# A change to a kernel

A Trainium2 kernel in Tile. Each change is traced through the code before it is run; then its result is given, and at the end why.

## The inputs

From the reference program:

~~~python
D_MODEL = 1024
BATCH = 1
SEQ = 512
DEPTH = 2
RW_HEADS = 8
RW_HEAD_DIM = 64
RW_WIDTH = RW_HEADS * RW_HEAD_DIM
RW_DECAY_RANK = 64
RW_ICLR_RANK = 64
RW_GATE_RANK = 128
RW_COLS = 3 * RW_WIDTH + RW_DECAY_RANK + RW_ICLR_RANK + RW_GATE_RANK
RW_GN_EPS = 64e-5
RET_HEADS = 4
RET_QK_DIM = 64
RET_V_DIM = 128
RET_QK_WIDTH = RET_HEADS * RET_QK_DIM
RET_V_WIDTH = RET_HEADS * RET_V_DIM
RET_COLS = 2 * RET_QK_WIDTH + 2 * RET_V_WIDTH
RET_CHUNK = 128
ROPE_BASE = 10000.0
SG_GROUPS = 4
SG_CHUNK = 128
SG_WIDTH = 512
SG_GROUP_DIM = SG_WIDTH // SG_GROUPS
SG_COLS = 2 * SG_WIDTH
N_BRANCH = 3
BRANCH_WIDTH = 512
GATE_COLS = N_BRANCH * D_MODEL
IN_COLS = RW_COLS + RET_COLS + SG_COLS + GATE_COLS
D_FF = 2816
CONV_WIDTH = 3
EPS = 1e-6
kernel_name = "hybrid_rwkv7_retention_sgu_gated_merge"
~~~

The reference program's inputs, by name, type and shape:

~~~text
x: float32 [1, 512, 1024]
norm1_g: float32 [2, 1024]
w_in: float32 [2, 1024, 7424]
rw_mu: float32 [2, 1792]
rw_w0: float32 [2, 512]
rw_w_up: float32 [2, 64, 512]
rw_a0: float32 [2, 512]
rw_a_up: float32 [2, 64, 512]
rw_g_up: float32 [2, 128, 512]
rw_k_k: float32 [2, 512]
rw_k_a: float32 [2, 512]
rw_r_k: float32 [2, 8, 64]
rw_lnx_g: float32 [2, 8, 64]
rw_lnx_b: float32 [2, 8, 64]
sg_ln_g: float32 [2, 512]
sg_ln_b: float32 [2, 512]
sg_w_s: float32 [2, 4, 128, 128]
sg_b: float32 [2, 4, 128]
w_branch: float32 [2, 3, 512, 1024]
w_out: float32 [2, 1024, 1024]
norm2_g: float32 [2, 1024]
ffn_w_up: float32 [2, 1024, 5632]
ffn_conv_w: float32 [2, 3, 5632]
ffn_conv_b: float32 [2, 5632]
ffn_w_down: float32 [2, 2816, 1024]
final_g: float32 [1024]
~~~

## The kernel

This version passes the check below. Parts that the changes do not touch are left out, as marked.

~~~python
import math
from contextlib import ExitStack, nullcontext, suppress
import numpy as np
import concourse.bass as bass
from concourse import mybir
F32 = mybir.dt.float32
F32R = mybir.dt.float32r
AF = mybir.ActivationFunctionType
ALU = mybir.AluOpType
AX = mybir.AxisListType
ADD, SUB, MUL, POW, MAX = ALU.add, ALU.subtract, ALU.mult, ALU.pow, ALU.max
L = 2
D = 1024
S = 512
NC = 4
NFF = 22
DFF = 2816
RWC, RETC, SGC = 1792, 1536, 1024
NU, NR, NFP = 31, 16, 39
FILL = (33, 3, 1)
NRAW = 3
AHEAD = {None: 2, "r": 3, "f": 3, "u": 5}
EXP_HALF = math.exp(-0.5)
PC = {}
# ... lines 25 to 29 left out
NPC = _o
CC = {}
# ... lines 32 to 35 left out
NCC = _o
class Emit:
    def __init__(self, ctx, tc, a, plan=None):
# ... lines 39 to 42 left out
        tp = lambda n, b, **k: ctx.enter_context(tc.tile_pool(name=n, bufs=b, **k))
# ... lines 44 to 51 left out
        self.cnt = 0
    def nm(self, s):
        self.cnt += 1
        return f"{s}_{self.cnt}"
    def u(self, shape=(128, 512), dt=F32, n="u"):
        return self.up.tile(list(shape), dt, name=self.nm(n), tag="u")
    def acc(self, shape=(128, 512)):
        return self.pa.tile(list(shape), F32, name=self.nm("acc"), tag="acc")
    def sm(self, shape=(128, 512)):
        return self.ps.tile(list(shape), F32, name=self.nm("sm"), tag="sm")
    def small(self, shape, n="s", bufs=None):
        kw = {} if bufs is None else {"bufs": bufs}
        return self.sp.tile(list(shape), F32, name=self.nm(n), tag=n, **kw)
    def rw(self, shape, n, bufs):
        return self.rwp.tile(list(shape), F32, name=self.nm(n), tag=n, bufs=bufs)
    def r(self, shape=(128, 512), dt=F32, n="r"):
        return self.rg.tile(list(shape), dt, name=self.nm(n), tag="r")
    def unit(self, name, l, i, c0, n=512):
        at = len(self.used)
# ... lines 71 to 84 left out
    def kept(self, i):
        if self.keep:
            self.tc.keep_in_program_order(i)
    def load(self, u):
        name, l, i, c0, n, _ = u
        raw = self.wp.tile([128, 512], F32, name=self.nm("wr"), tag="wr", bufs=NRAW)
        with self.tc.high_priority():
            self.kept(self.nc.sync.dma_start(raw[:, :n], self.a[name][l, i][:, c0:c0 + n]))
        self.raws.append(raw)
        self.nraw += 1
    def part(self, u):
        raw, n, pool = self.raws.pop(0), u[4], u[5]
        if pool is None:
            hi, lo = [self.wp.tile([128, 512], F32R, name=self.nm(t), tag=t, bufs=3) for t in ("wh", "wl")]
        else:
            hi, lo = [{"f": self.f, "r": self.r, "u": self.u}[pool](dt=F32R, n=t) for t in ("sh", "sl")]
        with self.tc.high_priority() if pool is None else nullcontext():
            self.kept(self.nc.scalar.copy(hi[:, :n], raw[:, :n]))
            self.kept(self.nc.vector.tensor_tensor(lo[:, :n], raw[:, :n], hi[:, :n], op=SUB))
        self.parts.append((hi, lo))
        self.npart += 1
    def split(self, src, al=None):
        al = al or self.u
        hi, lo = al(dt=F32R, n="hi"), al(dt=F32R, n="lo")
        self.nc.scalar.copy(hi, src)
        self.nc.vector.tensor_tensor(lo, src, hi, op=SUB)
        return hi, lo
    def mm3(self, ps, w, x, start, stop):
        (wh, wl), (xh, xl) = w, x
        def mm(*x, **y):
            i = self.nc.tensor.matmul(*x, **y)
            if self.pin:
                self.tc.keep_in_program_order(i)
        mm(ps, wh, xl, start=start, stop=False)
        mm(ps, wh, xh, start=False, stop=False)
        mm(ps, wl, xh, start=False, stop=stop)
    def matF(self, ps, w, xs):
        for _ in self.matFg(ps, w, xs):
            pass
    def matFg(self, ps, w, xs):
        K = len(xs)
        for k0 in range(0, K, 4):
            nk = min(4, K - k0)
            hi, lo = self.unit(*w[:3], w[3] + k0 * 128, nk * 128)
            for j in range(nk):
                k = k0 + j
                sl = slice(j * 128, j * 128 + 128)
                self.mm3(ps, (hi[:, sl], lo[:, sl]), xs[k], k == 0, k == K - 1)
            yield
    def colF(self, l, idx):
        ps = self.acc()
        self.matF(ps, ("wall", l, idx, 0), self.h)
        return ps
    def supK(self, l, idx):
        pss = [self.acc() for _ in range(NC)]
        for k in range(8):
            w = self.unit("wall", l, idx + k // 2, k % 2 * 512)
            xh, xl = self.h[k]
            for c in range(NC):
                cs = slice(c * 128, c * 128 + 128)
                self.mm3(pss[c], (xh[:, cs], xl[:, cs]), w, k == 0, k == 7)
            if k < 7:
                yield
        return pss
    def supT(self, l, idx):
        w = [self.unit("wall", l, idx + k // 2, k % 2 * 512) for k in range(8)]
        for c in range(NC):
            ps = self.acc()
            for k in range(8):
                (wh, wl), (xh, xl) = w[k], self.h[k]
                xh, xl = xh[:, c * 128:c * 128 + 128], xl[:, c * 128:c * 128 + 128]
                self.mm3(ps, (xh, xl), (wh, wl), k == 0, k == 7)
            yield c, ps
    def norm_z(self, st, xj, gname):
        g = self.p(gname, len(st["z"]))
        hi, lo = self.u(dt=F32R, n="hi"), self.u(dt=F32R, n="lo")
        self.kept(self.nc.scalar.activation(hi, xj, AF.Copy, scale=g))
        self.kept(self.nc.vector.scalar_tensor_tensor(lo, xj, g, hi, op0=MUL, op1=SUB))
        st["z"].append((hi, lo))
    def norm_sq(self, st, xj):
        sq = self.u(n="sq")
        self.kept(self.nc.scalar.activation(sq, xj, AF.Square))
        if st["acc"] is not None:
            self.kept(self.nc.vector.tensor_tensor(sq, st["acc"], sq, op=ADD))
        st["acc"] = sq
    def norm_new(self):
        return {"z": [], "acc": None}
    def norm_stats(self, st):
        nc = self.nc
        pt = self.sm((128, 4))
        for c in range(NC):
            self.tc.keep_in_program_order(nc.tensor.matmul(pt[:, c:c + 1], st["acc"][:, c * 128:c * 128 + 128], self.c("ones")[:, 0:1], start=True, stop=True))
        ms = self.small((128, 4), "ms")
        nc.vector.tensor_scalar(ms, pt, 1.0 / D, 1e-6, op0=MUL, op1=ADD)
        self.rsT = self.small((128, 4), "rs")
        nc.gpsimd.tensor_tensor(self.rsT, ms, self.c("mhalf")[:, 0:4], op=POW)
    def norm_rows(self):
        pb = self.sm()
        for c in range(NC):
            self.tc.keep_in_program_order(self.nc.tensor.transpose(pb[:, c * 128:c * 128 + 128], self.rsT[:, c:c + 1].to_broadcast([128, 128]), self.c("ident")))
        self.rsF = self.small((128, 512), "rsF", bufs=1)
        self.nc.scalar.copy(self.rsF, pb)
    def firstF(self, l, ids, st, at):
        self.h = st["z"]
        pss = [self.acc() for _ in ids]
        gs = [self.matFg(ps, ("wall", l, i, 0), self.h) for ps, i in zip(pss, ids)]
        self.pin = True
        for i, g in enumerate(gs + gs):
            if i == at[0]:
# ... lines 194 to 196 left out
            next(g)
        self.pin = False
        return pss
    def c(self, n):
        i = list(CC).index(n)
        end = list(CC.values())[i + 1] if i + 1 < len(CC) else NCC
        return self.con[:, CC[n]:end]
    def p(self, n, j):
        return self.pc[:, PC[n] + j:PC[n] + j + 1]
    def run(self):
        nc, tc, a, V = self.nc, self.tc, self.a, self.nc.vector
        self.con = self.cp.tile([128, NCC], F32, name="con")
        self.rst = self.cp.tile([128, 512], F32, name="rst")
        self.bonesR = self.cp.tile([128, 128], F32R, name="bonesR")
        self.ones = self.cp.tile([128, 128], F32, name="ones")
        V.memset(self.rst, 1.0)
        V.memset(self.ones, 1.0)
        nc.scalar.copy(self.small((128, 1), "ms"), self.rst[:, 0:1])
        wu = self.acc()
        for i in range(6):
            nc.tensor.matmul(wu[:, 0:256], self.rst[:, 0:128], self.rst[:, 256:512], start=True, stop=True)
        self.load_pc(0)
        st = self.norm_new()
        xs = [self.u(n="x") for _ in range(8)]
        self.keep = True
        with tc.high_priority():
            for j in range(8):
                tc.keep_in_program_order((nc.scalar if j in (1, 3) else nc.sync).dma_start(xs[j], a["xT"][:, j, :]))
                if self.plan and j in (0, 2, 3):
                    self.load(self.plan[self.nraw])
        for step in "z0 w z1 z2 w z3 w z4 z5 w z6 z7 w s0 s1 s2 w s3 s4 s5 s6 s7".split():
            if step == "w":
                if self.plan:
                    if self.nraw == self.npart:
                        self.load(self.plan[self.nraw])
                    self.part(self.plan[self.npart])
            elif step[0] == "z":
                self.norm_z(st, xs[int(step[1])], "n1")
            else:
                self.norm_sq(st, xs[int(step[1])])
        self.keep = False
        tc.keep_in_program_order(nc.scalar.dma_start(self.con, a["con"]))
        xd = [a["xT"][:, j, :] for j in range(8)]
        for l in range(L):
# ... lines 241 to 250 left out
    def load_pc(self, l):
        self.pc = self.sp.tile([128, NPC], F32, name=self.nm("pc"), tag="pc")
        self.tc.keep_in_program_order(self.nc.scalar.dma_start(self.pc, self.a["pcols"][l]))
    def mixer(self, l, nst):
        self.pool = None
        with self.tc.tile_pool(name=f"rw{l}", bufs=1) as rp:
            self.rwp = rp
            self.filler = self.fillers(l)
            st = self.rwkv(l, nst)
        for _ in self.filler:
            pass
        self.rp = self.tc.tile_pool(name=f"ff{l}", bufs=NFP)
# ... lines 263 to 277 left out
        for step in "S S 0 0 R U S 0 R 0 U S 0 0 R 0 0 R 2 2 Y 2 1 2 1 2 1 2 1 2 1 2 1 1 1".split():
            if step == "S":
                ysg.append(self.sgu_out(len(ysg)))
            elif step == "R":
                self.ret_chunk(next(chunk))
            elif step == "U":
                next(rest), next(rest)
            elif step == "Y":
                yret = self.ret_out()
            elif step == "0":
                mg.append(self.merge(l, 0, len(mg), yrw))
            elif step == "2":
                mg[m2] = self.merge(l, 2, m2, ysg, mg[m2])
                m2 += 1
# ... lines 292 to 294 left out
    def fillers(self, l):
        yield from self.gates(l)
        yield from self.ret_proj(l)
        self.ug = []
        yield from self.sgu_u(l, range(2))
    def gates(self, l):
        self.gd = {}
        for br in range(3):
            for m in range(8):
# ... lines 304 to 311 left out
                d = self.dp.tile([128, 512], F32, name=self.nm("gd"))
                self.nc.scalar.dma_start(d, t)
                self.gd[br, m] = d
                yield
    def fill(self, n, pin=False):
        self.pin = pin
        for _ in range(n):
            next(self.filler, None)
        self.pin = False
    def f(self, shape=(128, 512), dt=F32, n="a"):
        return self.fp.tile(list(shape), dt, name=self.nm(n), tag="a")
    def rwkv(self, l, nst):
        nc, V, A, a = self.nc, self.nc.vector, self.nc.scalar, self.a
        T, P = nc.tensor, nc.gpsimd
        q8 = lambda t: t.rearrange("p (c t) -> p c t", t=64)
        pcol = lambda n, w: self.pc[:, PC[n]:PC[n] + w]
        omu = self.small((128, 14), "omu", bufs=1)
        V.tensor_scalar(omu, pcol("mu", 14), -1.0, 1.0, op0=MUL, op1=ADD)
        haw = self.small((128, 8), "haw")
        V.tensor_scalar(haw, pcol("a0", 8), 0.5, None, op0=MUL)
        hka = self.small((128, 4), "hka")
        V.tensor_scalar(hka, pcol("ka", 4), 0.5, None, op0=MUL)
        oka = self.small((128, 4), "oka")
        V.tensor_scalar(oka, pcol("ka", 4), -0.5, 1.0, op0=MUL, op1=ADD)
        nkk = self.small((128, 4), "nkk")
        V.tensor_scalar(nkk, pcol("kk", 4), -0.5, None, op0=MUL)
        n2, nw = self.small((128, 32), "n2"), self.small((128, 4, 4, 2), "nw")
        wua = self.u(n="wua")
        self.tc.keep_in_program_order(nc.scalar.dma_start(wua, a["wua"][l]))
        Wh, Wl = self.split(wua)
        ids, at = ((12, 4, 0), (3, 4)) if l else ((12, 4, 0, 8), (6, 7))
        ready = dict(zip(ids, self.firstF(l, ids, nst, at)))
        def col(m):
            ps = ready.pop(m) if m in ready else self.colF(l, m)
            p = self.r(n="rwp")
            V.tensor_tensor(p, ps, self.rsF, op=MUL)
            t = self.r(n="rwc")
            A.activation(t, p, AF.Identity, scale=omu[:, m:m + 1])
            V.scalar_tensor_tensor(t[:, 1:], p[:, :511], self.p("mu", m), t[:, 1:], op0=MUL, op1=ADD)
            return t
        wa = col(12)
        A.activation(wa[0:64, :], wa[0:64, :], AF.Tanh)
        Xh, Xl = self.split(wa)
        GB = self.rwp.tile([128, 32, 128], F32, name=self.nm("GB"))
        F = self.rwp.tile([128, 4, 8], F32, name=self.nm("F"))
        ub = self.rwp.tile([128, 4, 2, 64], F32, name=self.nm("UB"))
        nc.gpsimd.memset(ub, 0.0)
        hv = [slice(0, 64), slice(64, 128)]
        AG, BK, Vf, bv = [], [], [], []
        kc, rc = [], []
        def cols3(m):
            kc.append(col(4 + m))
            rc.append(col(m))
            Vf.append(col(8 + m))
        def prep(m):
            k, r, v = kc[m], rc[m], Vf[m]
            ms = slice(m * 128, m * 128 + 128)
            pL, pA = self.sm(), self.sm()
            for i in range(3):
                w, x = (Wh, Wh, Wl)[i], (Xl, Xh, Xh)[i]
                for ks, o in ((slice(64, 128), pA), (slice(0, 64), pL)):
                    T.matmul(o, w[ks, ms], x[ks, :], start=i == 0, stop=i == 2)
            ag = self.rw((128, 2, 8, 128), "ag", 4)
            bk = self.rw((128, 8, 2, 64), "bk", 4)
            t1, t2, t3 = [self.rw((128, 2, 512), "cs", 3) for _ in range(3)]
            ld = t1[:, 0, :]
            cx = t1.rearrange("p a t -> p (a t)")[:, 504:1024].rearrange("p (c t) -> p c t", t=65)
            ci, tha = t2[:, 0, :], t2[:, 1, :]
            kkn = t3[:, 0, :]
            A.activation(kkn, k, AF.Square, scale=self.p("kk", m))
            pn = self.sm((128, 4, 2))
            for i in range(4):
                T.matmul(pn[:, i, :], kkn[:, i * 128:i * 128 + 128], self.c("bones2"), start=True, stop=True)
            V.tensor_scalar(nw[:, m], pn, 1e-24, None, op0=MAX)
            A.activation(ld, pL, AF.Tanh, scale=0.5, bias=haw[:, 4 + m:5 + m])
            V.tensor_scalar(ld, ld, -0.5 * EXP_HALF, -0.5 * EXP_HALF, op0=MUL, op1=ADD)
            V.tensor_tensor_scan(ci, self.rst, ld, 0.0, op0=MUL, op1=ADD)
            V.tensor_tensor(cx[:, :, 1:65], q8(ci), q8(ci)[:, :, 31:32].to_broadcast([128, 8, 64]), op=SUB)
            V.tensor_scalar(cx[:, :, 0:1], q8(ci)[:, :, 31:32], -1.0, None, op0=MUL)
            Eout = ci
            A.activation(q8(Eout), cx[:, :, 1:65], AF.Exp, scale=-1.0)
            A.activation(cx, cx, AF.Exp)
            Ein, Eex = cx[:, :, 1:65], cx[:, :, 0:64]
            f = F[:, m, 0:7]
            V.reciprocal(f, cx[:, 1:8, 0])
            V.tensor_tensor(f, f, cx[:, 0:7, 64], op=MUL)
            A.activation(tha, pA, AF.Tanh, scale=0.5, bias=haw[:, m:m + 1])
            for h in range(2):
                V.tensor_tensor(ag[hv[h], h, :, 64:128], q8(r)[hv[h]], Ein[hv[h]], op=MUL)
            for h in range(2):
                V.scalar_tensor_tensor(ag[hv[h], h, :, 0:64], q8(k)[hv[h]], self.p("kk", m)[hv[h]], Eex[hv[h]], op0=MUL, op1=MUL)
            V.scalar_tensor_tensor(kkn, tha, 1.0, k, op0=ADD, op1=MUL)
            A.activation(tha, tha, AF.Identity, scale=hka[:, m:m + 1], bias=oka[:, m:m + 1])
            for h in range(2):
                V.scalar_tensor_tensor(bk[hv[h], :, h, :], q8(kkn)[hv[h]], nkk[hv[h], m:m + 1], q8(Eout)[hv[h]], op0=MUL, op1=MUL)
            kp = k
            V.tensor_tensor(kp, k, tha, op=MUL)
            for h in range(2):
                V.tensor_tensor(bk[hv[h], :, 1 - h, :], q8(kp)[hv[h]], q8(Eout)[hv[h]], op=MUL)
            causal = lambda t: P.affine_select(t, t, [[0, 8], [1, 2], [1, 64]], ALU.is_ge, 0.0, base=-1, channel_multiplier=-1)
            for g in range(2):
                pgs = [self.sm((128, 4, 128)) for _ in range(2)]
                for j in range(4):
                    c = 4 * g + j
                    for h in range(2):
                        T.matmul(pgs[h][:, j, :], bk[hv[h], c, :, :].rearrange("p a t -> p (a t)"), ag[hv[h], h, c, :], start=True, stop=True)
                for h in range(2):
                    o = 1 - h
                    A.copy(GB[hv[h], 8 * m + 4 * g:8 * m + 4 * g + 4, :], pgs[h][hv[h]])
                    A.copy(ag[hv[o], h, 4 * g:4 * g + 4, :], pgs[h][hv[o]])
            for h in range(2):
                causal(GB[hv[h], 8 * m:8 * m + 8, :].rearrange("p c (a t) -> p c a t", a=2))
                causal(ag[hv[1 - h], h].rearrange("p c (a t) -> p c a t", a=2))
            d = bk[:, 0:7].rearrange("p c a t -> p c (a t)")
            P.tensor_tensor(d, d, f.unsqueeze(2).to_broadcast([128, 7, 128]), op=MUL)
            V.scalar_tensor_tensor(kp, r, self.p("rk", m), kp, op0=MUL, op1=MUL)
            kh, kl = self.split(kp, self.r)
            pbn = self.sm()
            T.matmul(pbn, self.bonesR, kl, start=True, stop=False)
            T.matmul(pbn, self.bonesR, kh, start=False, stop=True)
            V.tensor_tensor(kp, v, pbn, op=MUL)
            AG.append(ag); BK.append(bk); bv.append(kp)
        if l == 0:
            V.memset(self.rst[:, 0:512:64], 0.0)
            A.copy(self.bonesR, self.c("bones"))
        cols3(0)
        cols3(1)
        prep(0)
        cols3(2)
        prep(1)
        cols3(3)
        prep(2)
        gd = col(13)
        prep(3)
        A.activation(gd, gd, AF.Tanh, scale=0.5)
        V.tensor_scalar(gd, gd, 0.5, 0.5, op0=MUL, op1=ADD)
        for h in range(2):
            for i in range(2):
                V.reciprocal(n2[hv[h]].rearrange("p (m c i) -> p m c i", m=4, i=2)[:, :, :, i], nw[hv[i], :, :, h])
        self.solve(GB, n2)
        W, yT = [None] * 8, []
        fS = None
        po = self.tc.keep_in_program_order
        def vpair(c):
            pv = self.sm((128, 4, 128))
            for m in range(4):
                po(T.transpose(pv[:, m, :], Vf[m][:, c * 64:c * 64 + 128], self.c("ident")))
            wp = self.rw((128, 2, 4, 2, 64), "cs", 3)
            for i in range(2):
                W[c + i] = wp[:, i]
                for h in range(2):
                    A.copy(W[c + i][hv[1 - h], :, h, :], pv[hv[i], :, 64 * h:64 * h + 64])
        vpair(0)
        for h in range(2):
            P.memset(W[0][hv[h], :, h, :], 0.0)
        for c in range(8):
            if c % 2 == 0:
                y = self.r(n="y")
            elif c < 7:
                vpair(c + 1)
            w = W[c]
            if c < 7:
                pb = self.sm((128, 4, 128))
                for m in range(4):
                    po(T.transpose(pb[:, m, :], BK[m][:, c, :, :].rearrange("p a t -> p (a t)"), self.c("ident")))
                if c % 2 == 0:
                    bts = self.rw((128, 2, 4, 128), "cs", 3)
                bt = bts[:, c % 2]
                A.copy(bt, pb)
            self.fill(FILL[2], True)
            px, py = self.sm((128, 4, 64)), self.sm((128, 4, 64))
            for o, i in ((px, 0), (py, 64)):
                for m in range(4):
                    for h in range(2):
                        po(T.matmul(o[hv[h], m, :], AG[m][:, h, c, i:i + 64], w[:, m, h, :], start=m == 0, stop=i == 0, skip_group_check=True))
            A.copy(ub[hv[0], :, 0, :], px[hv[0]])
            V.tensor_copy(ub[hv[1], :, 1, :], px[hv[1]])
            self.fill(FILL[2], True)
            pu = self.sm((128, 2, 4, 64))
            for m in range(4):
                for h in range(2):
                    po(T.matmul(pu[hv[h], 0, m, :], GB[:, 8 * m + c, 0:64], ub[:, m, h, :], start=m == 0, stop=True, skip_group_check=True))
            A.copy(w[hv[0], :, 0, :], pu[hv[0], 0])
            V.tensor_copy(w[hv[1], :, 1, :], pu[hv[1], 0])
            for h in range(2):
                P.tensor_copy(ub[hv[h], :, h, :], w[hv[h], :, h, :])
            self.fill(FILL[2], True)
            if c < 7:
                for m in range(4):
                    for h in range(2):
                        po(T.matmul(pu[hv[h], 1, m, :], bt[:, m, hv[h]], w[:, m, h, :], start=False, stop=True, skip_group_check=True))
                wn = W[c + 1]
                for h in range(2):
                    d = wn[hv[h], :, h, :]
                    if c == 0:
                        V.tensor_copy(d, pu[hv[h], 1])
                    else:
                        V.tensor_tensor(d, pu[hv[h], 1], fS[hv[h]], op=ADD)
                if c < 6:
                    fS = self.rw((128, 4, 64), "fS", 2)
                    for h in range(2):
                        P.tensor_tensor(fS[hv[h]], wn[hv[h], :, h, :], F[hv[h], :, c + 1:c + 2].to_broadcast([64, 4, 64]), op=MUL)
            for m in range(4):
                for h in range(2):
                    po(T.matmul(py[hv[h], m, :], GB[:, 8 * m + c, 64:128], ub[:, m, h, :], start=False, stop=True, skip_group_check=True))
            yr = hv[c % 2]
            for h in range(2):
                A.copy(y[yr].rearrange("p (m h d) -> p m h d", h=2, d=64)[:, :, h, :], py[hv[h]])
            if c % 2 == 0:
                continue
            h8 = lambda t: t.rearrange("p (h d) -> p h d", d=64)
            s1 = self.small((128, 8), "s1")
            V.tensor_reduce(s1, h8(y), axis=AX.X, op=ADD)
            V.tensor_scalar(s1, s1, 1.0 / 64, None, op0=MUL)
            V.tensor_tensor(h8(y), h8(y), s1.unsqueeze(2).to_broadcast([128, 8, 64]), op=SUB)
            sq = self.r(n="ysq")
            A.activation(sq, y, AF.Square)
            s2 = self.small((128, 8), "s2")
            V.tensor_reduce(s2, h8(sq), axis=AX.X, op=ADD)
            V.tensor_scalar(s2, s2, 1.0 / 64, 64e-5, op0=MUL, op1=ADD)
            rs = self.small((128, 8), "rs8")
            nc.gpsimd.tensor_tensor(rs, s2, self.c("mhalf")[:, 0:8], op=POW)
            V.tensor_tensor(h8(y), h8(y), rs.unsqueeze(2).to_broadcast([128, 8, 64]), op=MUL)
            yT.append(y)
        return yT, bv, gd
    def rwkv_out(self, l, yT, bv, gd):
        nc, V, A, T, a = self.nc, self.nc.vector, self.nc.scalar, self.nc.tensor, self.a
        gw, gx = self.split(self.gup, self.f), self.split(gd, self.f)
        self.yrw = []
        for m in range(4):
            ms = slice(m * 128, m * 128 + 128)
            pt = self.sm()
            for c in range(NC):
                T.transpose(pt[:, c * 128:c * 128 + 128], yT[c][:, ms], self.c("ident"))
            t = self.f(n="yF")
            A.activation(t, pt, AF.Identity, scale=self.p("lg", m), bias=self.p("lb", m))
            V.tensor_tensor(t, t, bv[m], op=ADD)
            pg = self.sm()
            self.mm3(pg, (gw[0][:, ms], gw[1][:, ms]), gx, True, True)
            V.tensor_tensor(t, t, pg, op=MUL)
            self.yrw.append(self.split(t, self.f))
            yield
    def solve(self, G, n2):
        V, A, T = self.nc.vector, self.nc.scalar, self.nc.tensor
        flat = lambda t: t.rearrange("p t s -> p (t s)")
        grp = [slice(32 * i, 32 * i + 32) for i in range(4)]
        def diag(d):
            for i, R in enumerate(grp):
                g = G[R, :, 32 * (i % 2):32 * (i % 2) + 32]
                o, s = (d[R], g) if d is GD else (g, d[R])
                if i < 2:
                    A.copy(o, s)
                else:
                    self.nc.gpsimd.tensor_copy(o, s)
        GD = self.rw((128, 32, 32), "cs", 3)
        diag(GD)
        NS = self.rw((128, 32, 32), "cs", 3)
        TS = self.rw((128, 32, 32), "cs", 3)
        TMP = self.rwp.tile([128, 288], F32, name=self.nm("TMP"))
        V.memset(TS, 0.0)
        V.memset(flat(TS)[:, 0:1024:33], 1.0)
        V.transpose(NS, GD.rearrange("p u t -> p t u"))
        nu = TMP[:, 256:288]
        V.transpose(nu, n2)
        V.tensor_tensor(NS, NS, nu.unsqueeze(1).to_broadcast([128, 32, 32]), op=MUL)
        for k in range(31):
            r, c = 31 - k, k + 1
            tmp = TMP[:, :r * c].rearrange("p (r c) -> p r c", c=c)
            V.tensor_tensor(tmp, NS[:, k + 1:, k:k + 1].to_broadcast([128, r, c]),
                            TS[:, k:k + 1, :c].to_broadcast([128, r, c]), op=MUL)
            V.tensor_tensor(TS[:, k + 1:, :c], TS[:, k + 1:, :c], tmp, op=ADD)
        V.tensor_tensor(TS, TS, nu.unsqueeze(2).to_broadcast([128, 32, 32]), op=MUL)
        TD = self.rw((128, 32, 32), "cs", 3)
        V.transpose(TD.rearrange("p u s -> p s u"), TS.rearrange("p t s -> p s t"))
        TT = self.rw((128, 32, 32), "cs", 3)
        V.transpose(TT.rearrange("p u t -> p t u"), TS)
        diag(TT)
        lo = [slice(64 * h, 64 * h + 32) for h in range(2)]
        hi = [slice(64 * h + 32, 64 * h + 64) for h in range(2)]
        self.fill(FILL[0])
        for g in range(2):
            self.fill(FILL[1], g > 0)
            us = range(16 * g, 16 * g + 16)
            zs = self.r((128, 16, 32), n="zs")
            z = [self.sm((128, 16, 32)) for _ in range(2)]
            for i, u in enumerate(us):
                for h in range(2):
                    T.matmul(z[h][hi[h], i, :], G[lo[h], u, 32:64], TD[lo[h], u, :], start=True, stop=True)
            for h in range(2):
                A.copy(zs[hi[h]], z[h][hi[h]])
            self.fill(FILL[2], True)
            pt = [self.sm((128, 16, 32)) for _ in range(2)]
            for i, u in enumerate(us):
                for h in range(2):
                    T.matmul(pt[h][lo[h], i, :], zs[hi[h], i, :], TT[hi[h], u, :], start=True, stop=True)
            for h in range(2):
                A.copy(G[lo[h], 16 * g:16 * g + 16, 32:64], pt[h][lo[h]])
    def ret_proj(self, l):
        nc, V, A, a = self.nc, self.nc.vector, self.nc.scalar, self.a
        pss = yield from self.supK(l, 14)
        self.ro, self.vt, self.yg, self.R = [], [], [], None
        for c, ps in enumerate(pss):
            if c % 2 == 0:
                tab = [self.u((128, 2, 256), n="tab") for _ in range(2)]
                for i in range(2):
                    nc.scalar.dma_start(tab[i], a["rot"][:, i, c:c + 2, :])
            s = self.u(n="qs")
            A.activation(s, ps, AF.Identity, scale=self.rsT[:, c:c + 1])
            src = s.rearrange("p (h e d) -> p h e d", e=2, d=32)
            Cc, Ss = [t[:, c % 2, :].rearrange("p (h d) -> p h d", d=32) for t in tab]
            o = self.u(n="ro")
            ov = o.rearrange("p (h e d) -> p h e d", e=2, d=32)
            b = self.u((128, 8, 2, 32), n="rb_")
            V.tensor_tensor(ov, src, Cc.unsqueeze(2).to_broadcast([128, 8, 2, 32]), op=MUL)
            V.tensor_tensor(b[:, :, 0, :], src[:, :, 1, :], Ss, op=MUL)
            V.tensor_tensor(b[:, :, 1, :], src[:, :, 0, :], Ss, op=MUL)
            V.tensor_tensor(ov[:, :, 0, :], ov[:, :, 0, :], b[:, :, 0, :], op=SUB)
            V.tensor_tensor(ov[:, :, 1, :], ov[:, :, 1, :], b[:, :, 1, :], op=ADD)
            self.ro.append(o)
        yield
        pss = yield from self.supK(l, 18)
        for c, ps in enumerate(pss):
            t = self.u(n="vt")
            A.activation(t, ps, AF.Identity, scale=self.rsT[:, c:c + 1])
            self.vt.append(t)
        yield
        pss = yield from self.supK(l, 22)
        for c, ps in enumerate(pss):
            g, th = self.u(n="sgg"), self.u(n="sth")
            A.activation(g, ps, AF.Identity, scale=self.rsT[:, c:c + 1])
            A.activation(th, g, AF.Tanh, scale=0.5)
            V.scalar_tensor_tensor(g, th, 1.0, g, op0=ADD, op1=MUL)
            self.yg.append(g)
        yield
    def ret_heads(self):
        A, V, T = self.nc.scalar, self.nc.vector, self.nc.tensor
        self.qB, self.kF = [], []
        for j in range(2):
            row = [self.r((128, 2, 2, 128), n="qB") for _ in range(2)]
            for q in row:
                for h in range(2):
                    self.nc.gpsimd.memset(q[64 * h:64 * h + 64, :, 1 - h, :], 0.0)
            self.qB.append(row)
        for j in range(4):
            pt = self.sm((128, 4, 128))
            for c in range(NC):
                T.transpose(pt[:, c, :], self.ro[c][:, j * 128:j * 128 + 128], self.c("ident"))
            if j < 2:
                for i in range(2):
                    for h in range(2):
                        hs = slice(64 * h, 64 * h + 64)
                        (A.copy if h else V.tensor_copy)(self.qB[j][i][hs, :, h, :], pt[hs, 2 * i:2 * i + 2, :])
            else:
                t = self.r((128, 4, 128), n="kF")
                A.copy(t, pt)
                self.kF.append(t)
    def ret_chunk(self, c):
        nc, V, A, T = self.nc, self.nc.vector, self.nc.scalar, self.nc.tensor
# ... lines 670 to 672 left out
        for j in range(2):
            pS = self.sm((128, 2, 128))
            T.matmul(pS, self.kF[j][:, c, :], q[j], start=True, stop=True)
            sc = self.u((128, 2, 128), n="sc")
            V.tensor_tensor(sc, pS, self.c("rmask")[:, 256 * j:256 * j + 256].rearrange("p (h i) -> p h i", i=128), op=MUL)
            scs.append(sc)
        for j in range(2):
            pO = self.sm((128, 2, 128))
            if c > 0:
                for h in range(2):
                    T.matmul(pO[:, h, :], q[j][:, h, :], R[:, j, :], start=h == 0, stop=False, skip_group_check=True)
            for h in range(2):
                hs = slice((2 * j + h) * 128, (2 * j + h) * 128 + 128)
                T.matmul(pO[:, h, :], scs[j][:, h, :], v[:, hs], start=c == h == 0, stop=True, skip_group_check=True)
            y = self.u((128, 2, 128), n="ry")
            A.copy(y, pO)
            sq = self.u((128, 2, 128), n="rsq")
            A.activation(sq, y, AF.Square)
# ... lines 691 to 693 left out
            rr = self.small((128, 2), "rrr")
            nc.gpsimd.tensor_tensor(rr, ss, self.c("mhalf")[:, 0:2], op=POW)
            for h in range(2):
                o = g[:, (2 * j + h) * 128:(2 * j + h) * 128 + 128]
                V.scalar_tensor_tensor(o, y[:, h, :], rr[:, h:h + 1], o, op0=MUL, op1=MUL)
        if c < NC - 1:
            kd = self.r((128, 4, 64), n="kd")
            V.tensor_tensor(kd, self.ro[c][:, 256:512].rearrange("p (h d) -> p h d", d=64),
                            self.c("kdec").unsqueeze(2).to_broadcast([128, 4, 64]), op=MUL)
            pk = self.sm((128, 4, 128))
            for j in range(2):
                T.matmul(pk[:, 2 * j:2 * j + 2, :], kd[:, 2 * j:2 * j + 2, :].rearrange("p h d -> p (h d)"), v[:, j * 256:j * 256 + 256], start=j == 0, stop=True, skip_group_check=True)
            Rn = self.small((128, 2, 128), "R")
            for h in range(2):
# ... lines 708 to 714 left out
    def ret_out(self):
        out = []
        for h in range(4):
            pt = self.sm()
            for c in range(NC):
                self.nc.tensor.transpose(pt[:, c * 128:c * 128 + 128], self.yg[c][:, h * 128:h * 128 + 128], self.c("ident"))
            out.append(self.split(pt, self.f))
        return out
    def sgu_v(self, l):
        nc, V, A, a = self.nc, self.nc.vector, self.nc.scalar, self.a
        self.vg = []
        for c, ps in self.supT(l, 30):
# ... lines 727 to 734 left out
            rs = self.small((128, 1), "brs")
            nc.gpsimd.tensor_tensor(rs, ve, self.c("mhalf")[:, 0:1], op=POW)
            V.tensor_scalar(v, v, mv[:, 0:1], rs[:, 0:1], op0=SUB, op1=MUL)
            self.vg.append(v)
            yield
    def sgu_u(self, l, gs):
        for g in gs:
            pu = self.acc()
            f = self.matFg(pu, ("wall", l, 26 + g, 0), self.h)
            next(f)
            yield
            next(f)
            ug = self.u(n="sgu")
            self.nc.vector.tensor_tensor(ug, pu, self.rsF, op=MUL)
            self.nc.scalar.activation(ug, ug, AF.Gelu)
            self.ug.append(ug)
            yield
    def sgu_bias(self):
        nc, V = self.nc, self.nc.vector
        bs, ws = self.bs, self.ws
        pb = self.sm((128, 4, 128))
        nc.tensor.matmul(pb, self.ones, ws, start=True, stop=True)
        for g in range(4):
            V.scalar_tensor_tensor(bs[:, g, :], pb[:, g, :], self.p("sb", g), bs[:, g, :], op0=MUL, op1=ADD)
    def sgu_out(self, g):
        V, T = self.nc.vector, self.nc.tensor
        pm = self.sm((128, 4, 128))
        for c in range(NC):
            T.matmul(pm[:, c, :], self.vg[c][:, g * 128:g * 128 + 128], self.ws[:, g, :], start=True, stop=True)
        t = self.u((128, 4, 128), n="sgm")
        V.scalar_tensor_tensor(t, pm, self.p("sg", g), self.bs[:, g, :].unsqueeze(1).to_broadcast([128, 4, 128]), op0=MUL, op1=ADD)
        t2 = t.rearrange("p c i -> p (c i)")
        V.tensor_tensor(t2, t2, self.ug[g], op=MUL)
        return self.split(t2, self.f)
    def merge(self, l, br, m, y, sum=None, add=None):
        nc = self.nc
        t = self.f(n="gth")
        nc.gpsimd.dma_start(t, self.gd[br, m])
        ps = self.acc()
        self.matF(ps, ("wall", l, 58 + br * 4 + m // 2, m % 2 * 512), y)
        nc.vector.scalar_tensor_tensor(t, t, 1.0, ps, op0=ADD, op1=MUL)
        if sum is None:
            return t
        (add or nc.gpsimd).tensor_tensor(sum, sum, t, op=ADD)
        return sum
    def wout(self, l, mg, xd, st):
        nc, V = self.nc, self.nc.vector
# ... lines 782 to 792 left out
    def ffn_up(self, l, st):
        nc, V, A = self.nc, self.nc.vector, self.nc.scalar
        nt = [0]
        def at():
            nt[0] += 1
            return (self.f if nt[0] <= NFP else self.r)(dt=F32R, n="ah")
        act = []
        first = self.firstF(l, (78, 79, 80), st, (3, 4))
        for i in range(NFF):
# ... lines 802 to 815 left out
            V.tensor_tensor(th, th, v, op=MUL)
            hi, lo = at(), at()
            A.copy(hi, th)
            V.tensor_tensor(lo, th, hi, op=SUB)
            act.append((hi, lo))
        return act
    def ffn_down(self, l, act, x, st):
        nc, V = self.nc, self.nc.vector
# ... lines 824 to 826 left out
        for m in range(8):
            if l == L - 1 and m == 7:
                break
            ps = self.acc()
# ... lines 831 to 835 left out
            if l < L - 1:
                d = self.dp.tile([128, 512], F32, name=self.nm("xd"))
                nc.gpsimd.dma_start(d, x[m])
                xd.append(d)
        return x, xd
    def finish(self, l, act, x, acc):
        nc, V, A, T = self.nc, self.nc.vector, self.nc.scalar, self.nc.tensor
        self.pool = "u"
        w = [self.unit("wdn", l, 7, k * 512, min(512, DFF - k * 512)) for k in range(6)]
        po = self.tc.keep_in_program_order
        pt = self.sm((128, 4))
        hs = [slice(0, 256), slice(256, 512)]
        pss = [self.acc((128, 256)) for _ in range(2)]
        def prod(h, k0, k1):
            for k in range(k0, k1):
                ks = slice(k % 4 * 128, k % 4 * 128 + 128)
                (wh, wl), (xh, xl) = w[k // 4], act[k]
                self.mm3(pss[h], (wh[:, ks], wl[:, ks]), (xh[:, hs[h]], xl[:, hs[h]]), k == 0, k == NFF - 1)
        def square(h):
            xi = x[7][:, hs[h]]
            po(V.scalar_tensor_tensor(xi, pss[h], 0.5, xi, op0=MUL, op1=ADD))
            sq = self.u((128, 256), n="sq")
            A.activation(sq, xi, AF.Square)
            return sq
        def stats(h, sq):
            for e in range(2):
                c = 2 * h + e
                po(T.matmul(pt[:, c:c + 1], sq[:, 128 * e:128 * e + 128], self.c("ones"), start=False, stop=True, skip_group_check=True))
            ms, rs = self.small((128, 2), "ms"), self.small((128, 2), "rs")
            po(V.tensor_scalar(ms, pt[:, 2 * h:2 * h + 2], 1.0 / D, 1e-6, op0=MUL, op1=ADD))
            nc.gpsimd.tensor_tensor(rs, ms, self.c("mhalf")[:, 0:2], op=POW)
            return rs
        def out(h, rs):
            pb = self.sm((128, 256))
            for e in range(2):
                po(T.transpose(pb[:, 128 * e:128 * e + 128], rs[:, e:e + 1].to_broadcast([128, 128]), self.c("ident")))
            return pb
        def scale(h, pb, js):
            for j in js:
                t = self.u((128, 256), n="o")
                po(V.scalar_tensor_tensor(t, x[j][:, hs[h]], self.p("fg", j), pb, op0=MUL, op1=MUL))
                (nc.sync if j % 2 else nc.scalar).dma_start(self.a["out"][:, j, hs[h]], t)
        self.pin = True
        prod(0, 0, 8)
        for c in range(NC):
            po(T.matmul(pt[:, c:c + 1], acc[:, 128 * c:128 * c + 128], self.c("ones"), start=c == 0, stop=False, skip_group_check=True))
        prod(0, 8, NFF)
        sq = square(0)
# ... lines 884 to 891 left out
_INV_FREQ = [float.fromhex(s) for s in (
# ... lines 893 to 923 left out
def _chunks(w):
    K, N = w.shape
    return w.reshape(K // 128, 128, N // 128, 128).transpose(2, 1, 0, 3).reshape(N // 128, 128, K)
def _tblock(w):
    return w.reshape(4, 2, 128, 512).transpose(0, 2, 1, 3).reshape(4, 128, 1024)
def _cols(v):
    return v.reshape(-1, 128).T
# ... lines 931 to 964 left out
def kernel(**inputs):
# ... lines 966 to 970 left out
    for last in (False, True):
        nc = _bacc.Bacc("TRN2", target_bir_lowering=False, num_devices=1)
        args = {n: nc.dram_tensor(n, v.shape, F32, kind="ExternalInput").ap() for n, v in arrays.items()}
        args["out"] = nc.dram_tensor("out", (128, 8, S), F32, kind="ExternalOutput").ap()
# ... lines 975 to 984 left out
~~~

## The check

Each version is built for the chip and then run in the instruction-level simulator with its race detector on. The run must end, and the outputs must be finite and agree with the reference within bounds. A version can fail by a data race, a semaphore race, a deadlock, NaN or inf, wrong values, a read of memory that it has not written, or a refusal by the build. The simulator fills memory that was never written with NaN and refuses most reads of bytes that still belong to an earlier tile. Tile gives a tile its slot at its first write; tiles of one tag take their slots in the order in which the code first writes them, while other ready work may be reordered; a deadlock over slots is found when the kernel is built. The race detector takes semaphore waits and drains, with what follows from them, as order. Queue order serves between TensorE's matmuls and transposes, except in the row-tile case below; on another engine it does not order a compute instruction's write after an earlier compute instruction's read, whatever the distance. It also counts as data races, when nothing orders them, two engines on one PSUM bank and 32-partition quadrant, reads included; two matmuls from different row tiles of one tiling mode into one bank and quadrant; and two Pool instructions in which different Q7 cores both read or both write the same 16 partitions, the cores being counted from each operand's start partition. A wait on an engine's compute instruction covers its earlier compute instructions. Most reads of SBUF or PSUM bytes last written under another tensor's name are refused, padding included.

## Change 1, to the kernel above

~~~diff
--- before.py
+++ after.py
@@ -354,8 +354,7 @@
         Xh, Xl = self.split(wa)
         GB = self.rwp.tile([128, 32, 128], F32, name=self.nm("GB"))
         F = self.rwp.tile([128, 4, 8], F32, name=self.nm("F"))
-        ub = self.rwp.tile([128, 4, 2, 64], F32, name=self.nm("UB"))
-        nc.gpsimd.memset(ub, 0.0)
+        xb = self.rwp.tile([128, 4, 64], F32, name=self.nm("XB"))
         hv = [slice(0, 64), slice(64, 128)]
         AG, BK, Vf, bv = [], [], [], []
         kc, rc = [], []
@@ -467,7 +466,8 @@
         for c in range(8):
             if c % 2 == 0:
                 y = self.r(n="y")
-            elif c < 7:
+            self.fill(FILL[2], True)
+            if c % 2 and c < 7:
                 vpair(c + 1)
             w = W[c]
             if c < 7:
@@ -478,45 +478,48 @@
                     bts = self.rw((128, 2, 4, 128), "cs", 3)
                 bt = bts[:, c % 2]
                 A.copy(bt, pb)
+            pxy = self.sm((128, 2, 4, 64))
+            px, py = pxy[:, 0], pxy[:, 1]
+            for m in range(4):
+                for h in range(2):
+                    po(T.matmul(py[hv[1 - h], m, :], AG[m][:, h, c, 64:128], w[:, m, h, :], start=m == 0, stop=False, skip_group_check=True))
+            for m in range(4):
+                for h in range(2):
+                    po(T.matmul(px[hv[h], m, :], AG[m][:, h, c, 0:64], w[:, m, h, :], start=False, stop=True, skip_group_check=True))
+            A.copy(xb[hv[0]], px[hv[0]])
+            V.tensor_copy(xb[hv[1]], px[hv[1]])
             self.fill(FILL[2], True)
-            px, py = self.sm((128, 4, 64)), self.sm((128, 4, 64))
-            for o, i in ((px, 0), (py, 64)):
-                for m in range(4):
+            pu, pn = self.sm((128, 4, 64)), self.sm((128, 4, 64))
+            for m in range(4):
+                for h in range(2):
+                    po(T.matmul(pu[hv[h], m, :], GB[hv[h], 8 * m + c, 0:64], xb[hv[h], m, :], start=m == 0, stop=True, skip_group_check=True))
+                if c < 7:
                     for h in range(2):
-                        po(T.matmul(o[hv[h], m, :], AG[m][:, h, c, i:i + 64], w[:, m, h, :], start=m == 0, stop=i == 0, skip_group_check=True))
-            A.copy(ub[hv[0], :, 0, :], px[hv[0]])
-            V.tensor_copy(ub[hv[1], :, 1, :], px[hv[1]])
+                        po(T.matmul(pn[hv[h], m, :], bt[hv[1 - h], m, hv[h]], w[hv[1 - h], m, h, :], start=m == 0, stop=False, skip_group_check=True))
+            A.copy(w[hv[0], :, 0, :], pu[hv[0]])
+            V.tensor_copy(w[hv[1], :, 1, :], pu[hv[1]])
             self.fill(FILL[2], True)
-            pu = self.sm((128, 2, 4, 64))
             for m in range(4):
-                for h in range(2):
-                    po(T.matmul(pu[hv[h], 0, m, :], GB[:, 8 * m + c, 0:64], ub[:, m, h, :], start=m == 0, stop=True, skip_group_check=True))
-            A.copy(w[hv[0], :, 0, :], pu[hv[0], 0])
-            V.tensor_copy(w[hv[1], :, 1, :], pu[hv[1], 0])
-            for h in range(2):
-                P.tensor_copy(ub[hv[h], :, h, :], w[hv[h], :, h, :])
-            self.fill(FILL[2], True)
+                if c < 7:
+                    for h in range(2):
+                        po(T.matmul(pn[hv[h], m, :], bt[hv[h], m, hv[h]], w[hv[h], m, h, :], start=False, stop=True, skip_group_check=True))
+                for h in range(2):
+                    po(T.matmul(py[hv[1 - h], m, :], GB[hv[h], 8 * m + c, 64:128], w[hv[h], m, h, :], start=False, stop=True, skip_group_check=True))
             if c < 7:
-                for m in range(4):
-                    for h in range(2):
-                        po(T.matmul(pu[hv[h], 1, m, :], bt[:, m, hv[h]], w[:, m, h, :], start=False, stop=True, skip_group_check=True))
                 wn = W[c + 1]
                 for h in range(2):
                     d = wn[hv[h], :, h, :]
                     if c == 0:
-                        V.tensor_copy(d, pu[hv[h], 1])
+                        V.tensor_copy(d, pn[hv[h]])
                     else:
-                        V.tensor_tensor(d, pu[hv[h], 1], fS[hv[h]], op=ADD)
+                        V.tensor_tensor(d, pn[hv[h]], fS[hv[h]], op=ADD)
                 if c < 6:
                     fS = self.rw((128, 4, 64), "fS", 2)
                     for h in range(2):
                         P.tensor_tensor(fS[hv[h]], wn[hv[h], :, h, :], F[hv[h], :, c + 1:c + 2].to_broadcast([64, 4, 64]), op=MUL)
-            for m in range(4):
-                for h in range(2):
-                    po(T.matmul(py[hv[h], m, :], GB[:, 8 * m + c, 64:128], ub[:, m, h, :], start=False, stop=True, skip_group_check=True))
             yr = hv[c % 2]
             for h in range(2):
-                A.copy(y[yr].rearrange("p (m h d) -> p m h d", h=2, d=64)[:, :, h, :], py[hv[h]])
+                A.copy(y[yr].rearrange("p (m h d) -> p m h d", h=2, d=64)[:, :, h, :], py[hv[1 - h]])
             if c % 2 == 0:
                 continue
             h8 = lambda t: t.rearrange("p (h d) -> p h d", d=64)
@@ -554,6 +557,7 @@
     def solve(self, G, n2):
         V, A, T = self.nc.vector, self.nc.scalar, self.nc.tensor
         flat = lambda t: t.rearrange("p t s -> p (t s)")
+        po = self.tc.keep_in_program_order
         grp = [slice(32 * i, 32 * i + 32) for i in range(4)]
         def diag(d):
             for i, R in enumerate(grp):
@@ -596,16 +600,18 @@
             z = [self.sm((128, 16, 32)) for _ in range(2)]
             for i, u in enumerate(us):
                 for h in range(2):
-                    T.matmul(z[h][hi[h], i, :], G[lo[h], u, 32:64], TD[lo[h], u, :], start=True, stop=True)
-            for h in range(2):
-                A.copy(zs[hi[h]], z[h][hi[h]])
+                    po(T.matmul(z[h][(hi, lo)[i % 2][h], i, :], G[lo[h], u, 32:64], TD[lo[h], u, :], start=True, stop=True))
+            for h in range(2):
+                for e in range(2):
+                    A.copy(zs[hi[h], e::2], z[h][(hi, lo)[e][h], e::2])
             self.fill(FILL[2], True)
             pt = [self.sm((128, 16, 32)) for _ in range(2)]
             for i, u in enumerate(us):
                 for h in range(2):
-                    T.matmul(pt[h][lo[h], i, :], zs[hi[h], i, :], TT[hi[h], u, :], start=True, stop=True)
-            for h in range(2):
-                A.copy(G[lo[h], 16 * g:16 * g + 16, 32:64], pt[h][lo[h]])
+                    po(T.matmul(pt[h][(lo, hi)[i % 2][h], i, :], zs[hi[h], i, :], TT[hi[h], u, :], start=True, stop=True))
+            for h in range(2):
+                for e in range(2):
+                    A.copy(G[lo[h], 16 * g + e:16 * g + 16:2, 32:64], pt[h][(lo, hi)[e][h], e::2])
     def ret_proj(self, l):
         nc, V, A, a = self.nc, self.nc.vector, self.nc.scalar, self.a
         pss = yield from self.supK(l, 14)
~~~

### Trace

1. The hunks in order.
- Hunk 1: `ub` (zero-padded, Pool memset) is replaced by `xb`, [128, 4, 64], with no memset.
- Hunk 2: one `self.fill(FILL[2], True)` moves to the head of the chunk loop; `vpair(c + 1)` still runs for c = 1, 3, 5.
- Hunk 3: `px` and `py` share one `sm` tile `pxy`; `py` is written at `hv[1 - h]`; `pu` and `pn` become two `sm` tiles; the `pu`, `pn` and late `py` matmuls contract over 64 partitions instead of 128; the Pool copies into `ub` go; `y` reads `py[hv[1 - h]]`.
- Hunks 4 and 5: in `solve`, the matmuls are pinned with `po`, outputs alternate between quadrants `hi` and `lo` by `i % 2`, and the copies are split by `e`.

2. Removed `ub`. Its users were the `pu` and late `py` matmuls, both rewritten. `xb[hv[0]]` and `xb[hv[1]]` are written in full by `A.copy` and `V.tensor_copy` before `xb[hv[h], m, :]` is read. The zeros made the cross half vanish; contracting over `hv[h]` alone yields the same sum. The late `py` matmul now reads `w[hv[h], m, h, :]`, the bytes that `ub` used to copy.

3. `pxy` size and flags. 2 × 4 × 64 × 4 B = 2048 B, one bank; `px` is bytes 0 to 1023, `py` 1024 to 2047. The Trainium skill, page "PSUM — Partial Sum Buffer", states that a first matmul clears the written-bits of the whole bank on the quadrants it writes. At m = 0, h = 0 writes partitions 64-127 with start, h = 1 writes 0-63 with start: all four quadrants are cleared. m = 1..3 of `py` and all `px` matmuls have `start=False`, find clear bits, and overwrite. The late `py` matmuls find set bits and add. Values hold.

4. Engines on `pxy`. ScalarE reads `px[hv[0]]`, quadrants 0-1; VectorE reads `px[hv[1]]`, quadrants 2-3: disjoint. Do the late `py` writes collide with these reads of the same bank? Late `py` with h = 0 writes quadrants 2-3 and reads `w[hv[0], m, 0, :]`, written by ScalarE from `pu`. In queue order it follows the `pu` matmuls, which waited for both `xb` copies. The `px` reads are therefore complete.

5. Row tiles into `pu`. h = 0 reads partitions 0-63 (row 0) and writes 0-63; h = 1 reads 64-127 (row 64) and writes 64-127. The row tiles differ, the quadrants differ too, so the check's rule of bank and quadrant is not met.

6. Row tiles into `py`. The early matmuls have K = 128, M = 64; the late ones K = 64, M = 64, a different tiling mode. Late h = 0 is row 0 into quadrants 2-3, late h = 1 is row 64 into quadrants 0-1. `px` writes are K = 128. Each quadrant of the bank sees one row tile per mode.

7. Row tiles into `pn`, c = 0. First group: h = 0 reads `bt[hv[1], m, hv[0]]`, row 64, and writes `pn[hv[0]]`; h = 1 is row 0 into `pn[hv[1]]`. Second group: h = 0 reads `bt[hv[0], m, hv[0]]`, row 0, into `pn[hv[0]]`; h = 1 is row 64 into `pn[hv[1]]`. Same mode (64 × 64), same bank and quadrants, different row tiles. Queue order does not serve here, so a semaphore path is needed.

8. Issue order on TensorE for the first group, all under `po`: pu(0,0), pu(0,1), pn(0,0), pn(0,1), and so on to pu(3,0), pu(3,1), pn(3,0), pn(3,1). The second group's pn(m,h) reads `w[hv[h], m, h, :]`, written by `A.copy(w[hv[0], :, 0, :], pu[hv[0]])` or the VectorE twin. These copies need `pu` only: ScalarE waits for pu(3,0) at the least, VectorE for pu(3,1). A wait covers earlier TensorE instructions, so pn(0..2, both h) of the first group are ordered before the second group. pn(3,0) and pn(3,1) come after pu(3,1) and are not covered by those waits.

9. Does another edge cover pn(3,·)? The first-group `pn` reads `w[hv[1 - h], m, h, :]`: for h = 0 partitions 64-127 at index 0, for h = 1 partitions 0-63 at index 1. The copies write partitions 0-63 at index 0 and 64-127 at index 1. The bytes are disjoint, so no write-after-read forces the copies to wait on `pn`. `pu` and `pn` are separate live tiles in separate banks, so bank ordering does not tie the `pu` reads to `pn` writes. The `fill` between the groups puts pinned filler matmuls into the TensorE queue; their waits concern weight splits, and the copies of `w` need not follow them. `unit` and `gates` are partly left out. On the printed lines, first-group pn(3,0) (row 64) and second-group pn(0,0) (row 0) both write quadrants 0-1 of the `pn` bank with only queue order between them; pn(3,0) of the two groups even share bytes. This is the pair the check counts as a data race. An incidental wait through filler work could hide it on a given trip, but the pattern repeats for c = 0..6 in both layers, 14 trips; c = 7 skips `pn`.

10. `pn` values. Start at m = 0 for both h clears all quadrants; m = 1..3 overwrite; the second group adds the `hv[h]` half of the former 128-row contraction. The `hv[1 - h]` half of `w` comes from `vpair`, already written. The sum equals the old `pu[:, 1]`.

11. `solve`. `z[h]` is 16 × 32 × 4 B = 2048 B. For h = 0 all matmuls read row 0 (`lo[0]`), writing quadrant 1 for even i and quadrant 0 for odd i; for h = 1 row 64 into quadrants 3 and 2 of its own tile. `pt[0]` sees row 32 only, `pt[1]` row 96 only. One row tile per bank. The copies match: e = 0 reads `hi` at even slots, e = 1 reads `lo` at odd slots into `zs[hi[h], 1::2]`; `G[lo[h], 16 * g + e:16 * g + 16:2, 32:64]` has 8 entries against `pt[h][..., e::2]` with 8. Only written slots are read, and only ScalarE reads them, after waits on the last writers. `solve` runs before the chunk loop and raises nothing.

12. PSUM slots. Live `sm` tiles per chunk: `pb` or `pv` briefly, then `pxy`, `pu`, `pn`, three as before with `px`, `py`, `pu`. The pool depth is in `__init__`, left out.

13. Weighing. Values, shapes and first writes close in steps 2 to 6, 10 and 11. The open fault is the `pn` accumulation split across two row tiles into one bank and quadrant, where the m = 3 matmuls of the first group fall behind the last instruction the `w` copies wait on. It depends on no incidental wait covering them, and it is first met at chunk 0 of layer 0. The forecast is a data race.

Verdict before the run: it fails with a data race (chance of passing: 36 in 100).

### Result

The version failed with a data race.

~~~text
PsumBankConflict: PSUM bank conflict (core 0): PE WRITE(sm_466_2335) and the earlier PE WRITE(sm_466_2335) both use PSUM bank 7, partitions 0-31, and nothing orders them: the earlier instruction is PE instruction #1145 and engine PE is only synchronized with PE instructions through #1144. PSUM collision: two Tensor Engine matmuls from different row tiles (stationary operands at SBUF partitions 64 and 0, tiling mode 64x64) write the same PSUM bank quadrant (partitions 0-63 and 0-63) without ordering. The PE array runs different row tiles of one tiling mode concurrently; on trn2 this is NRT error 1004 (PSUM_COLLISION) at 4 or more fp32 columns per matmul and silently wrong sums at 1-2 columns.
Prior Instruction I-2350 :  PE Matmult out=[dt.float32@sm_466_2335_set+192:[[256, 64], [1, 64]]] in=[dt.float32@cs_451_2258_set+65920:[[1024, 64], [1, 64]], dt.float32@cs_459_2294_set+65920:[[1024, 64], [1, 64]]] start_tensor_calc=False stop_tensor_calc=False tile_size=(64, 64) tile_position=(64, 0) 
Current Instruction I-2377 :  PE Matmult wait:S[Activation_49]>=219 out=[dt.float32@sm_466_2335_set:[[256, 64], [1, 64]]] in=[dt.float32@cs_451_2258_set:[[1024, 64], [1, 64]], dt.float32@cs_459_2294_set:[[1024, 64], [1, 64]]] start_tensor_calc=False stop_tensor_calc=True tile_size=(64, 64) tile_position=(0, 0) 
~~~

## Trying a fix

Steps 7 to 9 found this fault. PE instruction #1145, I-2350, is first-group `pn(3,0)`: row 64, offset 192, partitions 0-63. I-2377 is second-group `pn(0,0)`: row 0, same bank and partitions. Its wait reaches only #1144, which is `pu(3,1)` in the printed order.

~~~diff
--- before.py
+++ after.py
@@ -492,9 +492,9 @@
             pu, pn = self.sm((128, 4, 64)), self.sm((128, 4, 64))
             for m in range(4):
-                for h in range(2):
-                    po(T.matmul(pu[hv[h], m, :], GB[hv[h], 8 * m + c, 0:64], xb[hv[h], m, :], start=m == 0, stop=True, skip_group_check=True))
                 if c < 7:
                     for h in range(2):
                         po(T.matmul(pn[hv[h], m, :], bt[hv[1 - h], m, hv[h]], w[hv[1 - h], m, h, :], start=m == 0, stop=False, skip_group_check=True))
+                for h in range(2):
+                    po(T.matmul(pu[hv[h], m, :], GB[hv[h], 8 * m + c, 0:64], xb[hv[h], m, :], start=m == 0, stop=True, skip_group_check=True))
             A.copy(w[hv[0], :, 0, :], pu[hv[0]])
             V.tensor_copy(w[hv[1], :, 1, :], pu[hv[1]])
~~~

Both first-group `pn` matmuls of m = 3 now precede `pu(3,0)` and `pu(3,1)`. The copies into `w` wait on those, and each second-group `pn` waits on its copy, so both quadrant pairs are ordered. Sums and start flags stay. `pn` now takes its slot before `pu`, but still three tiles are held. The left-out pool depth and a fault hidden later in the chunk loop are the remaining risks; both look small. Chance of passing: 87 in 100.

The patched version passed the check.

The run confirms that the new order closes the reported pair and that no further fault shows under the check; the patched version was not run on a chip. The patch cures the fault: the waits behind the copies into `w` now follow the whole first `pn` group. It gives up the overlap of those copies with `pn(3,0)` and `pn(3,1)`.

## Why change 1 failed

The rule comes from the message and the check: writes from different row tiles of one tiling mode into one bank and quadrant need a wait or an explicit drain between them. Before the change, one full-K matmul per m and h read all of `bt[:, m, hv[h]]`, so no row tiles met here. The Trainium skill, page "PSUM — Partial Sum Buffer", reports error 1004 for such writes at 4 or more fp32 columns; these have 64 (not run on a chip).

The trace in hindsight. The forecast was right, and steps 7 to 9 decided it. Step 8's "ScalarE waits for pu(3,0)" is not settled by the message: it shows order through pu(3,1), one matmul later, without saying which wait gave it; pn(3,0) stays uncovered either way. The counts hold: 2048 B for `pxy` and `z[h]`, 8 entries per `e`, 7 × 2 = 14 trips. Step 9's doubt that a filler wait could hide the pair rested on the left-out parts of `unit` and `gates`; the result shows none covered the reported pair. Step 12's "three as before" is false as a count of live tiles: in the original code the last reads of `px`, which fill `ub`, stand before the first write of `pu`, which can wait for the slot of `px`, so only two of `px`, `py`, `pu` had to be live at once, while for c < 7 `pxy`, `pu` and `pn` now all are. The pool depth is in the left-out part of `__init__`; the build found no deadlock, and the patched version passed, so the slots sufficed.

To carry over. When matmuls from different row tiles of one tiling mode write the same PSUM bank and quadrant, as when a K = 128 accumulation is split into two 64-row halves, queue order does not order them. Unless an explicit drain stands between them, find the last TensorE instruction that TensorE's waits up to and including the later matmul's cover, directly or through another engine, and check that each earlier matmul from another row tile into that bank and quadrant is that instruction or is queued before it. Any wait that covers it will do.
